# A change to a kernel

A Trainium2 kernel in Tile. Each change is traced through the code before it is run; then its result is given, and at the end why.

## The inputs

From the reference program:

~~~python
D_MODEL = 1024
BATCH = 1
SEQ = 2048
DEPTH = 1
CHUNK = 64
GMLP_BLOCK = 128
SB_QBLOCK = 128
MIX_WIDTH = D_MODEL
WIDTH_A = MIX_WIDTH // 2
WIDTH_B = MIX_WIDTH - WIDTH_A
HEAD_DIM = 64
HEADS_A = WIDTH_A // HEAD_DIM
HEADS_B = WIDTH_B // HEAD_DIM
IN_WIDTH = 3 * WIDTH_A + 4 * WIDTH_B
DEEPNORM_ALPHA = (2 * DEPTH) ** 0.25
DEEPNORM_BETA = (8 * DEPTH) ** -0.25
LN_EPS = 1e-5
kernel_name = "hybrid_gmlp_stickbreaking_deepnorm_adaln"
_first_inputs = setup_inputs
_narrow_inputs = setup_inputs
_drawn_inputs = setup_inputs
def setup_inputs(seed: int = 0) -> dict:
    key = jax.random.key(seed)
    ks = jax.random.split(key, 12)
    f32 = jnp.float32
    x = jax.random.normal(ks[0], (BATCH, SEQ, D_MODEL), f32)
    c = jax.random.normal(ks[1], (BATCH, D_MODEL), f32)
    w_ada = jax.random.normal(ks[2], (DEPTH, D_MODEL, 3 * D_MODEL), f32) * (0.1 * D_MODEL ** -0.5)
    b_ada = jax.random.normal(ks[3], (DEPTH, 3 * D_MODEL), f32) * 0.02
    w_in = jax.random.normal(ks[4], (DEPTH, D_MODEL, IN_WIDTH), f32) * D_MODEL ** -0.5
    ln_v_g = 1.0 + 0.02 * jax.random.normal(ks[5], (DEPTH, WIDTH_A), f32)
    ln_v_b = 0.02 * jax.random.normal(ks[6], (DEPTH, WIDTH_A), f32)
    w_spatial = jax.random.normal(ks[7], (DEPTH, HEADS_A, GMLP_BLOCK, GMLP_BLOCK), f32) * GMLP_BLOCK ** -0.5
    b_spatial = 1.0 + 0.02 * jax.random.normal(ks[8], (DEPTH, HEADS_A, GMLP_BLOCK), f32)
    w_out = jax.random.normal(ks[9], (DEPTH, MIX_WIDTH, D_MODEL), f32) * (MIX_WIDTH ** -0.5 * DEEPNORM_BETA)
    ln_g = 1.0 + 0.02 * jax.random.normal(ks[10], (DEPTH, D_MODEL), f32)
    ln_b = 0.02 * jax.random.normal(ks[11], (DEPTH, D_MODEL), f32)
    return {"x": x, "c": c, "w_ada": w_ada, "b_ada": b_ada, "w_in": w_in,
            "ln_v_g": ln_v_g, "ln_v_b": ln_v_b, "w_spatial": w_spatial, "b_spatial": b_spatial,
            "w_out": w_out, "ln_g": ln_g, "ln_b": ln_b}
def setup_inputs(seed=0):
    import zlib
    import numpy as np
    out = dict(_first_inputs(seed))
    spreads = {}
    factors = {'b_ada': 4.771,
     'ln_v_g': 8.0,
     'ln_v_b': 8.0,
     'b_spatial': 8.0,
     'ln_g': 2.923,
     'ln_b': 2.83}
    for name, (base, spread) in spreads.items():
        noise = np.random.default_rng([zlib.crc32(name.encode()), seed]).standard_normal(out[name].shape)
        drawn = base * np.exp(spread * noise) if base else spread * noise
        out[name] = __import__('jax').numpy.asarray(drawn.astype(out[name].dtype))
    for name, factor in factors.items():
        out[name] = (out[name] * factor).astype(out[name].dtype)
    return out
def setup_inputs(seed=0):
    out = dict(_narrow_inputs(seed))
    wider = {'ln_v_g': 6.09, 'ln_v_b': 5.61, 'b_spatial': 5.46, 'ln_g': 3.28, 'ln_b': 3.29}
    for name, times in wider.items():
        mean = out[name].mean()
        out[name] = (mean + times * (out[name] - mean)).astype(out[name].dtype)
    return out
def setup_inputs(seed=0):
    import zlib
    import numpy as np
    out = dict(_drawn_inputs(seed))
    spreads = {}
    factors = {}
    for name, (base, spread) in spreads.items():
        noise = np.random.default_rng([zlib.crc32(name.encode()), seed]).standard_normal(out[name].shape)
        drawn = base * np.exp(spread * noise) if base else spread * noise
        out[name] = __import__('jax').numpy.asarray(drawn.astype(out[name].dtype))
    for name, factor in factors.items():
        out[name] = (out[name] * factor).astype(out[name].dtype)
    return out
~~~

## The kernel

This version passes the check below.

~~~python
import math
from contextlib import ExitStack
import concourse.bass as bass
import concourse.tile as tile
from concourse import mybir
from concourse.masks import make_identity
from concourse._compat import with_exitstack
F32 = mybir.dt.float32
F32R = mybir.dt.float32r
AF = mybir.ActivationFunctionType
ALU = mybir.AluOpType
PSUM = bass.MemoryType.PSUM
DRAM = bass.MemoryType.DRAM
P = 128
D = 1024
S = 2048
NB = D // P
CH = 512
NC = S // CH
H = 8
HD = 64
WA = 512
EPS = 1e-5
ALPHA = 2.0 ** 0.25
GC2 = 1.0 / 0.044715
GSC = 2.0 * math.sqrt(2.0 / math.pi) * 0.044715
ZSC = 1.0 / math.sqrt(HD)
NEG = -(2.0 ** 100)
G_U, G_VA, G_ZA, G_Q, G_K, G_VB, G_ZB = range(7)
@with_exitstack
def layer_kernel(ctx: ExitStack, tc: tile.TileContext, x, c, w_ada, b_ada, w_in, ln_v_g, ln_v_b,
                 w_spatial, b_spatial, w_out, ln_g, ln_b, out):
    nc = tc.nc
    x = x[0]
    c = c[0]
    w_ada = w_ada[0]
    b_ada = b_ada[0]
    w_in = w_in[0]
    w_out = w_out[0]
    out = out[0]
    const = ctx.enter_context(tc.tile_pool(name="const", bufs=1))
    dram = ctx.enter_context(tc.tile_pool(name="dram", bufs=1, space=DRAM))
    k_d = [dram.tile([2, H, HD, CH], F32, name=f"k_d{i}") for i in range(NC)]
    q_d = [dram.tile([2, H, HD, CH], F32, name=f"q_d{i}") for i in range(NC)]
    v_d = [dram.tile([H, 4, P, P], F32, name=f"v_d{i}") for i in range(NC)]
    zb_d = [dram.tile([4, P, CH], F32, name=f"zb_d{i}") for i in range(NC)]
    ht_d = [dram.tile([NB, P, 2, CH], F32, name=f"ht_d{i}") for i in range(NC)]
    gm_d = [dram.tile([P, 4, WA], F32, name=f"gm_d{i}") for i in range(NC)]
    ma_d = [dram.tile([P, 2, 4, CH], F32, name=f"ma_d{i}") for i in range(NC)]
    mb_d = [dram.tile([P, 2, 4, CH], F32, name=f"mb_d{i}") for i in range(NC)]
    wo_d = dram.tile([NB, P, 2, D], F32, name="wo_d")
    store = nc.sync
    def split(hi, lo, src, eng=None):
        if eng == "act":
            nc.scalar.copy(hi, src)
        else:
            nc.vector.tensor_copy(hi, src)
        nc.vector.tensor_tensor(lo, src, hi.bitcast(F32), op=ALU.subtract)
    mhalf = const.tile([P, 1], F32, name="mhalf")
    nc.vector.memset(mhalf, -0.5)
    def rstd(dst, var):
        nc.gpsimd.tensor_scalar(dst, var, EPS, None, op0=ALU.add)
        nc.gpsimd.tensor_tensor(dst, dst, mhalf, op=ALU.pow)
    ident = const.tile([P, P], F32, name="ident")
    make_identity(nc, ident)
    ident_r = const.tile([P, P], F32R, name="ident_r")
    nc.vector.tensor_copy(ident_r, ident)
    ones = const.tile([P, P], F32, name="ones")
    nc.vector.memset(ones, 1.0)
    mask_f = const.tile([P, P], F32, name="mask_f")
    nc.gpsimd.memset(mask_f, 0.0)
    nc.gpsimd.affine_select(mask_f, mask_f, pattern=[[-1, P]], compare_op=ALU.is_gt, fill=NEG,
                            base=0, channel_multiplier=1)
    mask_r = const.tile([P, P], F32R, name="mask_r")
    nc.vector.tensor_copy(mask_r, mask_f)
    zero = const.tile([P, 1], F32, name="zero")
    nc.vector.memset(zero, 0.0)
    c_t = const.tile([P, NB], F32, name="c_t")
    nc.sync.dma_start(c_t, c.rearrange("(b p) -> p b", p=P))
    mod_t = const.tile([P, 2 * NB], F32, name="mod_t")
    right = ctx.enter_context(tc.tile_pool(name="right", bufs=1, side="right"))
    ps = ctx.enter_context(tc.tile_pool(name="ps", bufs=1, space=PSUM))
    def w8(nm, shape=(P, 4, 512), dt=F32R):
        return right.tile(list(shape), dt, tag="w", bufs=8, name=nm)
    def raw4(nm, shape=(P, 2, 512)):
        return right.tile(list(shape), F32, tag="raw", bufs=3, name=nm)
    def ht4(nm, shape=(P, 2, CH), dt=F32R):
        return right.tile(list(shape), dt, tag="ht", bufs=8, name=nm)
    def r2(nm, dt=F32, shape=(P, 512)):
        return right.tile(list(shape), dt, tag="t2", bufs=8, name=nm)
    def pj(nm, shape=(P, 512)):
        return ps.tile(list(shape), F32, tag="pj", bufs=2, name=nm)
    def tr(nm, shape=(P, 512)):
        return ps.tile(list(shape), F32, tag="tr", bufs=3, name=nm)
    def zt(nm):
        return ps.tile([P, 2, CH], F32, tag="z", bufs=1, name=nm)
    def load_quarter(ws, g, b2, nm):
        raw = raw4(f"raw_{nm}_{b2}")
        nc.sync.dma_start(raw, w_in[b2 * 256:(b2 + 1) * 256, g * 512:(g + 1) * 512]
                          .rearrange("(b p) n -> p b n", p=P))
        hi, lo = ws[b2 // 2]
        sl = slice(2 * (b2 % 2), 2 * (b2 % 2) + 2)
        split(hi[:, sl, :], lo[:, sl, :], raw, "act")
    def load_split(g, nm):
        ws = []
        for b4 in range(2):
            hi, lo = w8(f"wh_{nm}_{b4}"), w8(f"wl_{nm}_{b4}")
            ws.append((hi, lo))
            for b2 in (2 * b4, 2 * b4 + 1):
                load_quarter(ws, g, b2, nm)
        return ws
    def load_ht(ci, nm):
        hts = []
        for b in range(NB):
            ht = ht4(f"ht_{nm}_{ci}_{b}")
            nc.sync.dma_start(ht.bitcast(F32), ht_d[ci][b])
            hts.append(ht)
        return hts
    def proj_nat(acc, hts, ws, t):
        sl = slice(t * P, (t + 1) * P)
        for b in range(NB):
            hh, hl = hts[b][:, 0, sl], hts[b][:, 1, sl]
            wh, wl = ws[b // 4][0][:, b % 4, :], ws[b // 4][1][:, b % 4, :]
            nc.tensor.matmul(acc, hh, wh, start=(b == 0), stop=False)
            nc.tensor.matmul(acc, hh, wl, start=False, stop=False)
            nc.tensor.matmul(acc, hl, wh, start=False, stop=(b == NB - 1))
            yield 648
    def proj_tr(acc, hts, ws, m):
        sl = slice(m * P, (m + 1) * P)
        for b in range(NB):
            hh, hl = hts[b][:, 0, :], hts[b][:, 1, :]
            wh, wl = ws[b // 4][0][:, b % 4, sl], ws[b // 4][1][:, b % 4, sl]
            nc.tensor.matmul(acc, wh, hh, start=(b == 0), stop=False)
            nc.tensor.matmul(acc, wl, hh, start=False, stop=False)
            nc.tensor.matmul(acc, wh, hl, start=False, stop=(b == NB - 1))
            yield 648
    def silu(dst, src):
        nc.scalar.activation(dst, src, AF.Sigmoid)
        nc.vector.tensor_tensor(dst, src, dst, op=ALU.mult)
    def gelu(t, dst, src):
        nc.scalar.copy(dst, src)
        nc.scalar.activation(t, src, AF.Square)
        nc.vector.scalar_tensor_tensor(t, t, GC2, dst, op0=ALU.add, op1=ALU.mult)
        nc.scalar.activation(t, t, AF.Sigmoid, scale=GSC)
        nc.vector.tensor_tensor(dst, dst, t, op=ALU.mult)
    def store_heads(t2, eng, dst, src, nm):
        hi, lo = t2(f"eh_{nm}", F32R), t2(f"el_{nm}", F32R)
        split(hi, lo, src, "act")
        for i, e in enumerate((hi, lo)):
            eng.dma_start(dst[i], e.bitcast(F32))
    def run(gen):
        for _ in gen:
            pass
    with ExitStack() as sa:
        pa = sa.enter_context(tc.tile_pool(name="pa", bufs=1))
        gates = []
        def p2(nm, dt=F32):
            return pa.tile([P, CH], dt, tag="t2a", bufs=8, name=nm)
        bada_t = pa.tile([P, 2 * NB], F32, name="bada_t")
        nc.sync.dma_start(bada_t, b_ada[0:2 * D].rearrange("(b p) -> p b", p=P))
        def hta(nm, shape=(P, 2, CH), dt=F32R):
            return pa.tile(list(shape), dt, tag="hta", bufs=8, name=nm)
        def load_x(ci, b2):
            xt = pa.tile([P, 4, 256], F32, tag="xt", bufs=4, name=f"xt_{ci}_{b2}")
            nc.sync.dma_start(xt, x[ci * CH:(ci + 1) * CH, b2 * 256:(b2 + 1) * 256]
                              .rearrange("(t p) n -> p t n", p=P))
            return xt
        def turn_x(ci, b, xt):
            tp = tr(f"xT_{ci}_{b}")
            for t in range(4):
                nc.tensor.transpose(tp[:, t * P:(t + 1) * P], xt[:, t, (b % 2) * P:(b % 2 + 1) * P], ident)
            return tp
        def modulate(ci, b, tp):
            hf = p2(f"hf_{ci}_{b}")
            nc.scalar.activation(hf, tp, AF.Identity, bias=mod_t[:, b:b + 1], scale=mod_t[:, NB + b:NB + b + 1])
            ht = hta(f"hta_{ci}_{b}") if ci % 2 else ht4(f"hta_{ci}_{b}")
            split(ht[:, 0, :], ht[:, 1, :], hf, "act" if ci == 0 else None)
            if ci:
                nc.gpsimd.dma_start(ht_d[ci][b], ht.bitcast(F32))
            return ht
        def modulation(qd):
            macc = p2(f"macc_{qd}").rearrange("p (two n) -> p two n", two=2)
            for b2 in range(NB // 2):
                wt = hta(f"wada_{qd}_{b2}", (P, 2, 2, 256), F32)
                for i in range(2):
                    nc.sync.dma_start(wt[:, :, i, :], w_ada[b2 * 256:(b2 + 1) * 256,
                                                            i * D + qd * 256:i * D + (qd + 1) * 256]
                                      .rearrange("(b p) n -> p b n", p=P))
                for i in range(2):
                    b = 2 * b2 + i
                    if b == 0:
                        nc.vector.tensor_scalar(macc, wt[:, i], c_t[:, 0:1], None, op0=ALU.mult)
                    else:
                        nc.vector.scalar_tensor_tensor(macc, wt[:, i], c_t[:, b:b + 1], macc,
                                                       op0=ALU.mult, op1=ALU.add)
            return macc
        def modulation_sum(qd, macc):
            mod_ps = ps.tile([P, 4], F32, tag="tr", bufs=3, name=f"mod_ps_{qd}")
            for i in range(2):
                for j in range(2):
                    nc.tensor.matmul(mod_ps[:, 2 * i + j:2 * i + j + 1], macc[:, i, j * P:(j + 1) * P],
                                     ones[:, 0:1], start=True, stop=True)
            for i in range(2):
                cs = slice(i * NB + 2 * qd, i * NB + 2 * qd + 2)
                nc.vector.scalar_tensor_tensor(mod_t[:, cs], mod_ps[:, 2 * i:2 * i + 2], float(i), bada_t[:, cs],
                                               op0=ALU.add, op1=ALU.add)
        def make_gate():
            gacc = raw4("gacc", (P, D))
            for b in range(NB):
                wt = raw4(f"wgate_{b}", (P, D))
                nc.sync.dma_start(wt, w_ada[b * P:(b + 1) * P, 2 * D:3 * D])
                if b == 0:
                    nc.vector.tensor_scalar(gacc, wt, c_t[:, 0:1], None, op0=ALU.mult)
                else:
                    nc.vector.scalar_tensor_tensor(gacc, wt, c_t[:, b:b + 1], gacc, op0=ALU.mult, op1=ALU.add)
                if b % 2:
                    yield 0
            gate = raw4("gate", (P, D))
            gates.append(gate)
            bg = raw4("bgate", (P, D))
            nc.sync.dma_start(bg, b_ada[2 * D:3 * D].unsqueeze(0).broadcast_to([P, D]))
            yield 0
            for i in range(2):
                cs = slice(i * 512, (i + 1) * 512)
                gp = pj(f"gp_{i}")
                nc.tensor.matmul(gp, ones, gacc[:, cs], start=True, stop=True)
                nc.vector.scalar_tensor_tensor(gate[:, cs], gp, 1.0, bg[:, cs], op0=ALU.add, op1=ALU.add)
                yield 0
        def mm3(acc, hts, ws, b, m, tr_):
            sl = slice(m * P, (m + 1) * P)
            wh, wl = ws[b // 4][0][:, b % 4, :], ws[b // 4][1][:, b % 4, :]
            hh, hl = hts[b][:, 0, :], hts[b][:, 1, :]
            trip = ((wh[:, sl], hh), (wl[:, sl], hh), (wh[:, sl], hl)) if tr_ else \
                ((hh[:, sl], wh), (hh[:, sl], wl), (hl[:, sl], wh))
            for i, (l_, r_) in enumerate(trip):
                nc.tensor.matmul(acc, l_, r_, start=(b == 0 and i == 0), stop=(b == NB - 1 and i == 2))
        def put_k(ci, m, acc):
            store_heads(p2, nc.gpsimd, k_d[ci].rearrange("two (m h) d s -> two m (h d) s", h=2)[:, m], acc, f"k{ci}_{m}")
        def put_v(ci, m, acc):
            vt = pa.tile([P, H, 2, HD], F32R, tag="vt", bufs=2, name=f"vt_{ci}_{m}")
            split(vt[:, :, 0, :], vt[:, :, 1, :], acc.rearrange("p (h d) -> p h d", d=HD), "act")
            nc.gpsimd.dma_start(v_d[ci][:, m].rearrange("h p e -> p h e"),
                              vt.bitcast(F32).rearrange("p h two d -> p h (two d)"))
        w_k = [(w8(f"wh_k_{i}"), w8(f"wl_k_{i}")) for i in range(2)]
        w_v = [(w8(f"wh_v_{i}"), w8(f"wl_v_{i}")) for i in range(2)]
        with tc.manual_schedule(engines={mybir.EngineType.PE, mybir.EngineType.SP}):
            zacc = zt("acc0")
            accs = [(pj("pk_0_0"), w_k, 0, True), (pj("pk_0_1"), w_k, 1, True), (tr("pk_0_2"), w_k, 2, True),
                    (ps.tile([P, 512], F32, tag="pv", bufs=1, name="pk_0_3"), w_k, 3, True),
                    (zacc[:, 0, :], w_v, 0, False), (zacc[:, 1, :], w_v, 1, False)]
            hts = []
            for qd in range(4):
                macc = modulation(qd)
                xt = load_x(0, qd)
                load_quarter(w_k, G_K, qd, "k")
                load_quarter(w_v, G_VB, qd, "v")
                modulation_sum(qd, macc)
                for b in (2 * qd, 2 * qd + 1):
                    hts.append(modulate(0, b, turn_x(0, b, xt)))
                for b in (2 * qd, 2 * qd + 1):
                    for acc, ws, m, tr_ in accs:
                        mm3(acc, hts, ws, b, m, tr_)
            xnext = [load_x(1, b2) for b2 in range(NB // 2)]
            for b in range(NB):
                nc.gpsimd.dma_start(ht_d[0][b], hts[b].bitcast(F32))
            for m in range(4):
                put_k(0, m, accs[m][0])
            for m in range(2):
                put_v(0, m, accs[4 + m][0])
            nxt = []
            prep = make_gate()
            for ci in range(NC):
                steps = [(w_k, m, True) for m in range(4)] if ci else []
                steps += [(w_v, m, False) for m in range(0 if ci else 2, 4)]
                atoms = len(steps) * NB
                due = [atoms - 1 - (NB - 1 - b) * (3 if ci else 2) for b in range(NB)]
                xt = xnext if ci == 0 else [load_x(ci + 1, b2) for b2 in range(NB // 2)] if ci < NC - 1 else []
                for n, (ws, m, tr_) in enumerate(steps):
                    acc = pj(f"pkv_{ci}_{n}")
                    for b in range(NB):
                        mm3(acc, hts, ws, b, m, tr_)
                        while ci < NC - 1 and len(nxt) < NB and due[len(nxt)] <= n * NB + b:
                            bb = len(nxt)
                            nxt.append(modulate(ci + 1, bb, turn_x(ci + 1, bb, xt[bb // 2])))
                    (put_k if tr_ else put_v)(ci, m, acc)
                    if ci >= 1:
                        next(prep, None)
                    if ci == NC - 1 and n == 3:
                        w_q = load_split(G_Q, "q")
                hts, nxt = nxt, []
            run(prep)
            w_z = load_split(G_ZB, "z")
    at = ctx.enter_context(tc.tile_pool(name="at", bufs=1))
    def prep_out():
        for b in range(NB):
            raw = raw4(f"woraw_{b}", (P, D))
            nc.sync.dma_start(raw, w_out[b * P:(b + 1) * P, :])
            nc.vector.tensor_tensor(raw, raw, gates[0], op=ALU.mult)
            for i in range(2):
                cs = slice(i * 512, (i + 1) * 512)
                hi, lo = r2(f"woh_{b}_{i}", F32R), r2(f"wol_{b}_{i}", F32R)
                split(hi, lo, raw[:, cs], "act")
                nc.sync.dma_start(wo_d[b][:, 0, cs], hi.bitcast(F32))
                nc.sync.dma_start(wo_d[b][:, 1, cs], lo.bitcast(F32))
            yield 0
    prep = []
    def qz_chunk(ci):
        hts = load_ht(ci, "qz")
        for m in range(4):
            acc = pj(f"pq_{ci}_{m}")
            yield from proj_tr(acc, hts, w_q, m)
            store_heads(r2, store, q_d[ci].rearrange("two (m h) d s -> two m (h d) s", h=2)[:, m], acc, f"q{ci}_{m}")
        for m in range(4):
            acc = pj(f"pz_{ci}_{m}")
            yield from proj_tr(acc, hts, w_z, m)
            sg = r2(f"sz_{ci}_{m}")
            silu(sg, acc)
            store.dma_start(zb_d[ci][m], sg)
            if prep:
                yield next(prep[0], 0)
    waiting = []
    def later(ns, gen):
        waiting.append([ns, gen])
    def gmlp_v():
        w_va = load_split(G_VA, "va")
        ws = w8("ws", (P, 2, H, P))
        ws_raw = raw4("ws_raw", (P, H, P))
        nc.sync.dma_start(ws_raw, w_spatial[0].rearrange("h i j -> i h j"))
        ws_f = raw4("ws_f", (P, H, P))
        for g in range(2):
            tp = tr(f"wsT_{g}")
            for i in range(4):
                nc.tensor.transpose(tp[:, i * P:(i + 1) * P], ws_raw[:, 4 * g + i, :], ident)
            nc.scalar.copy(ws_f[:, 4 * g:4 * g + 4, :], tp.rearrange("p (a b) -> p a b", b=P))
            yield 900
        nc.vector.memset(ws_f[64:128, :, 0:64], 0.0)
        split(ws[:, 0], ws[:, 1], ws_f)
        bs_t = const.tile([P, H], F32, name="bs_t")
        nc.sync.dma_start(bs_t, b_spatial[0].rearrange("h i -> i h"))
        lvgb = raw4("lvgb", (P, 2, WA))
        nc.sync.dma_start(lvgb[:, 0, :], ln_v_g.broadcast_to([P, WA]))
        nc.sync.dma_start(lvgb[:, 1, :], ln_v_b.broadcast_to([P, WA]))
        for ci in range(NC):
            hts = load_ht(ci, "va")
            vh, vl = w8(f"vh_{ci}", (P, 4, WA)), w8(f"vl_{ci}", (P, 4, WA))
            for t in range(4):
                acc = pj(f"pva_{ci}_{t}")
                yield from proj_nat(acc, hts, w_va, t)
                gv = r2(f"gv_{ci}_{t}")
                gelu(r2(f"gt_{ci}_{t}"), gv, acc)
                st = const.tile([P, 6], F32, tag="st6", bufs=2, name=f"st_{ci}_{t}")
                nc.vector.bn_stats(st, gv)
                mv = const.tile([P, 2], F32, tag="mv", bufs=2, name=f"mv_{ci}_{t}")
                nc.vector.bn_aggr(mv, st)
                rs = const.tile([P, 1], F32, tag="rs", bufs=2, name=f"rs_{ci}_{t}")
                rstd(rs, mv[:, 1:2])
                nc.vector.scalar_tensor_tensor(gv, gv, mv[:, 0:1], lvgb[:, 0, :], op0=ALU.subtract, op1=ALU.mult)
                nc.vector.scalar_tensor_tensor(gv, gv, rs, lvgb[:, 1, :], op0=ALU.mult, op1=ALU.add)
                split(vh[:, t, :], vl[:, t, :], gv, "act")
            for hp in range(H // 2):
                later(9000 + 2000 * hp, mix(ci, hp, vh, vl, ws, bs_t))
    def mix(ci, hp, vh, vl, ws, bs_t):
        mp = pj(f"mp_{ci}_{hp}", (P, 2, 4, HD))
        mx = r2(f"mx_{ci}_{hp}", F32, (P, 4, P))
        for i in range(2):
            h = 2 * hp + i
            cs = slice(h * HD, (h + 1) * HD)
            nc.tensor.matmul(mp[:, i], ws[:, 0, h, :], vh[:, :, cs], start=True, stop=False)
            nc.tensor.matmul(mp[:, i], ws[:, 1, h, :], vh[:, :, cs], start=False, stop=False)
            nc.tensor.matmul(mp[:, i], ws[:, 0, h, :], vl[:, :, cs], start=False, stop=True)
        for i in range(2):
            h = 2 * hp + i
            nc.scalar.activation(mx[:, :, i * HD:(i + 1) * HD], mp[:, i], AF.Identity, bias=bs_t[:, h:h + 1])
        store.dma_start(gm_d[ci][:, :, hp * P:(hp + 1) * P], mx)
        yield 660
    def gmlp_uz():
        w_u = load_split(G_U, "u")
        w_za = load_split(G_ZA, "za")
        for ci in range(NC):
            hts = load_ht(ci, "uz")
            for ts in ((0, 1, 2, 3),) if ci in (0, NC - 1) else ((0, 1), (2, 3)):
                mxs = {}
                for t in ts:
                    mxs[t] = mx = r2(f"mxl_{ci}_{t}")
                    nc.sync.dma_start(mx, gm_d[ci][:, t, :])
                    acc = pj(f"pu_{ci}_{t}")
                    yield from proj_nat(acc, hts, w_u, t)
                    gu = r2(f"gu_{ci}_{t}")
                    gelu(r2(f"gtu_{ci}_{t}"), gu, acc)
                    nc.vector.tensor_tensor(mx, mx, gu, op=ALU.mult)
                for t, mx in mxs.items():
                    acc = pj(f"pza_{ci}_{t}")
                    yield from proj_nat(acc, hts, w_za, t)
                    sg = r2(f"sga_{ci}_{t}")
                    silu(sg, acc)
                    nc.vector.tensor_tensor(mx, mx, sg, op=ALU.mult)
                    oh, ol = r2(f"oh_{ci}_{t}", F32R), r2(f"ol_{ci}_{t}", F32R)
                    split(oh, ol, mx, "act")
                    later(8000, turn_a(ci, t, oh, ol))
    def turn_a(ci, t, oh, ol):
        for i, o_ in enumerate((oh, ol)):
            tp = tr(f"oT_{ci}_{t}_{i}", (P, 4, P))
            for m in range(4):
                nc.tensor.transpose(tp[:, m, :].bitcast(F32R), o_[:, m * P:(m + 1) * P], ident_r)
            ot = r2(f"oTs_{ci}_{t}_{i}", F32, (P, 4, P))
            nc.scalar.copy(ot, tp)
            store.dma_start(ma_d[ci][:, i, :, t * P:(t + 1) * P], ot)
            yield 224
    wo = []
    lgb = []
    def out_chunk(ci):
        if not wo:
            for b in range(NB):
                w = w8(f"wo_{b}", (P, 2, D))
                nc.sync.dma_start(w.bitcast(F32), wo_d[b])
                wo.append(w)
            for i, v in enumerate((ln_g, ln_b)):
                w = ht4(f"lgb_{i}", (P, D), F32)
                nc.sync.dma_start(w, v.broadcast_to([P, D]))
                lgb.append(w)
        for t in range(4):
            nm = f"{ci}_{t}"
            rows = slice(ci * CH + t * P, ci * CH + (t + 1) * P)
            mts = []
            for i in range(2):
                mt = ht4(f"mt_{nm}_{i}", (P, NB, P))
                for j, src in enumerate((ma_d, mb_d)):
                    nc.sync.dma_start(mt[:, 4 * j:4 * j + 4, :].bitcast(F32), src[ci][:, i, :, t * P:(t + 1) * P])
                mts.append(mt)
            xr = raw4(f"xr_{nm}", (P, D))
            nc.sync.dma_start(xr, x[rows, :])
            st = const.tile([P, 2, 6], F32, tag="st12", bufs=2, name=f"ost_{nm}")
            accs = [pj(f"po_{nm}_{i}") for i in range(2)]
            step = 4 if ci == 0 and t == 0 else NB
            for b0 in range(0, NB, step):
                for i in range(2):
                    acc, cs = accs[i], slice(i * 512, (i + 1) * 512)
                    for b in range(b0, b0 + step):
                        nc.tensor.matmul(acc, mts[0][:, b, :], wo[b][:, 0, cs], start=(b == 0), stop=False)
                        nc.tensor.matmul(acc, mts[0][:, b, :], wo[b][:, 1, cs], start=False, stop=False)
                        nc.tensor.matmul(acc, mts[1][:, b, :], wo[b][:, 0, cs], start=False, stop=(b == NB - 1))
                        yield 648
                    if b0 + step == NB:
                        nc.vector.scalar_tensor_tensor(xr[:, cs], xr[:, cs], ALPHA, acc, op0=ALU.mult, op1=ALU.add)
                        nc.vector.bn_stats(st[:, i, :], xr[:, cs])
            mv = const.tile([P, 2], F32, tag="mv", bufs=2, name=f"omv_{nm}")
            nc.vector.bn_aggr(mv, st)
            rs = const.tile([P, 1], F32, tag="rs", bufs=2, name=f"ors_{nm}")
            rstd(rs, mv[:, 1:2])
            nc.vector.scalar_tensor_tensor(xr, xr, mv[:, 0:1], lgb[0], op0=ALU.subtract, op1=ALU.mult)
            nc.vector.scalar_tensor_tensor(xr, xr, rs, lgb[1], op0=ALU.mult, op1=ALU.add)
            store.dma_start(out[rows, :], xr)
    def a2(nm, dt=F32):
        return at.tile([P, CH], dt, tag="t2", bufs=6, name=nm)
    class Head:
        def __init__(self, ci, h):
            self.k, self.v = {}, {}
            for s_ in range(ci, -1, -1):
                self.k[s_] = at.tile([P, CH], F32R, tag="ks", bufs=6, name=f"ks_{ci}_{h}_{s_}")
                for i in range(2):
                    nc.sync.dma_start(self.k[s_][i * HD:(i + 1) * HD].bitcast(F32), k_d[s_][i, h])
                if s_ == ci:
                    self.q = at.tile([P, 2, CH], F32R, tag="qt", bufs=2, name=f"qt_{ci}_{h}")
                    for i in range(2):
                        nc.sync.dma_start(self.q[i * HD:(i + 1) * HD].bitcast(F32), q_d[ci][:, h].rearrange("two d s -> d two s"))
                self.v[s_] = at.tile([P, 4, P], F32R, tag="vs", bufs=6, name=f"vs_{ci}_{h}_{s_}")
                nc.sync.dma_start(self.v[s_].bitcast(F32), v_d[s_][h].rearrange("b p e -> p b e"))
    heads, outs = {}, {}
    class Unit:
        def __init__(self, ci, h, g, s_, prev):
            self.ci, self.h, self.g, self.s, self.prev = ci, h, g, s_, prev
            self.nm = f"{ci}_{h}_{g}_{s_}"
            self.diag = s_ == ci
            self.wid = [P * (2 * g + 1), P * (2 * g + 2)] if self.diag else [CH, CH]
            self.size = sum(self.wid)
            self.rng = [(slice(j, j + 1), self.wid[j]) for j in range(2)] if self.diag else [(slice(0, 2), CH)]
            self.nkb = self.wid[1] // P
            self.j0 = [0 if (kb + 1) * P <= self.wid[0] else 1 for kb in range(self.nkb)]
        def load(self):
            if self.g == 0 and self.diag:
                heads[self.ci, self.h] = Head(self.ci, self.h)
        def scores(self):
            hd = heads[self.ci, self.h]
            z = zt(f"z_{self.nm}")
            for j in range(2):
                qs = slice((2 * self.g + j) * P, (2 * self.g + j + 1) * P)
                w_ = self.wid[j]
                nc.tensor.matmul(z[:, j, 0:w_], hd.q[:, 0, qs], hd.k[self.s][:, 0:w_], start=True, stop=False)
                nc.tensor.matmul(z[:, j, 0:w_], hd.q[:, 1, qs], hd.k[self.s][:, 0:w_], start=False,
                                 stop=not self.diag)
                if self.diag:
                    nc.tensor.matmul(z[:, j, w_ - P:w_], ident_r, mask_r, start=False, stop=True)
            self.kp = at.tile([P, 2, CH + 1], F32, tag="kp", bufs=2, name=f"kp_{self.nm}")
            self.sg = at.tile([P, 2, CH], F32, tag="sg", bufs=2, name=f"sg_{self.nm}")
            for js, w_ in self.rng:
                nc.scalar.activation(self.kp[:, js, 0:w_], z[:, js, 0:w_], AF.Sigmoid, scale=-ZSC)
            for js, w_ in self.rng:
                nc.scalar.activation(self.sg[:, js, 0:w_], z[:, js, 0:w_], AF.Sigmoid, scale=ZSC)
        def weights(self):
            kp, sg = self.kp, self.sg
            self.whi = at.tile([P, 2, CH], F32R, tag="whi", bufs=1, name=f"ahi_{self.nm}")
            self.wlo = at.tile([P, 2, CH], F32R, tag="wlo", bufs=1, name=f"alo_{self.nm}")
            if not self.diag:
                nc.gpsimd.tensor_copy(kp[:, :, CH:CH + 1], self.prev.kp[:, :, 0:1])
            for j in range(2):
                w_ = self.wid[j]
                if self.diag:
                    nc.gpsimd.memset(kp[:, j, w_:w_ + 1], 1.0)
                nc.vector.tensor_tensor_scan(kp[:, j, 0:w_][:, ::-1], kp[:, j, 0:w_][:, ::-1],
                                             zero.broadcast_to([P, w_]),
                                             1.0 if self.diag else self.prev.kp[:, j, 0:1],
                                             op0=ALU.mult, op1=ALU.add)
            for js, w_ in self.rng:
                nc.vector.tensor_tensor(sg[:, js, 0:w_], sg[:, js, 0:w_], kp[:, js, 1:w_ + 1], op=ALU.mult)
                split(self.whi[:, js, 0:w_], self.wlo[:, js, 0:w_], sg[:, js, 0:w_])
            self.wt = []
        def turn(self, i):
            src, tag = ((self.whi, "wth"), (self.wlo, "wtl"))[i]
            dst = at.tile([P, 4, 256], F32R, tag=tag, bufs=1, name=f"{tag}_{self.nm}")
            self.wt.append(dst)
            for k2 in range(self.nkb // 2):
                tp = tr(f"tr_{self.nm}_{tag}_{k2}", (P, 2, 256))
                for e in range(2):
                    kb = 2 * k2 + e
                    for j in range(self.j0[kb], 2):
                        nc.tensor.transpose(tp[:, e, j * P:(j + 1) * P].bitcast(F32R),
                                            src[:, j, kb * P:(kb + 1) * P], ident_r)
                if self.j0[2 * k2 + 1] == 0:
                    nc.scalar.copy(dst[:, 2 * k2:2 * k2 + 2, :], tp)
                else:
                    nc.scalar.copy(dst[:, 2 * k2, :], tp[:, 0])
                    nc.scalar.copy(dst[:, 2 * k2 + 1, P:256], tp[:, 1, P:256])
        def values(self):
            ci, h, g = self.ci, self.h, self.g
            hd = heads[ci, h]
            if self.diag:
                self.pv = ps.tile([P, 256], F32, tag="pv", bufs=1, name=f"pv_{ci}_{h}_{g}")
            else:
                self.pv = self.prev.pv
            for kb in range(self.nkb):
                cs = slice(self.j0[kb] * P, 256)
                nc.tensor.matmul(self.pv[:, cs], hd.v[self.s][:, kb, :], self.wt[0][:, kb, cs],
                                 start=self.diag and kb == 0, stop=False)
                nc.tensor.matmul(self.pv[:, cs], hd.v[self.s][:, kb, :], self.wt[1][:, kb, cs],
                                 start=False, stop=self.s == 0 and kb == self.nkb - 1)
            if self.s > 0:
                return
            m = h // 2
            if h % 2 == 0 and g == 0:
                outs[ci, m] = a2(f"ot_{ci}_{m}")
            o_t = outs[ci, m]
            hv = at.tile([HD, 256], F32, tag="hv", bufs=2, name=f"hv_{ci}_{h}_{g}")
            nc.scalar.copy(hv, self.pv[0:HD, :])
            r0 = HD * (h % 2)
            nc.vector.tensor_tensor(o_t[r0:r0 + HD, g * 256:(g + 1) * 256], self.pv[HD:P, :], hv, op=ALU.add)
            if h % 2 == 1 and g == 1:
                zb = a2(f"zb_{ci}_{m}")
                nc.sync.dma_start(zb, zb_d[ci][m])
                nc.vector.tensor_tensor(o_t, o_t, zb, op=ALU.mult)
                hi, lo = a2(f"mh_{ci}_{m}", F32R), a2(f"ml_{ci}_{m}", F32R)
                split(hi, lo, o_t)
                store.dma_start(mb_d[ci][:, 0, m, :], hi.bitcast(F32))
                store.dma_start(mb_d[ci][:, 1, m, :], lo.bitcast(F32))
    units = []
    for ci in range(NC):
        for h in range(H):
            for g in range(2):
                prev = None
                for s_ in range(ci, -1, -1):
                    prev = Unit(ci, h, g, s_, prev)
                    units.append(prev)
    total = [sum(u.size for u in units if u.ci == ci) for ci in range(NC)]
    done = set()
    def pieces():
        prep.append(prep_out())
        for ci in range(1, NC):
            yield from qz_chunk(ci)
            done.add(ci)
        yield from prep.pop()
        yield from gmlp_v()
        yield from gmlp_uz()
        for ci in range(NC - 1):
            yield from out_chunk(ci)
        done.add("all")
    def with_waiting(gen):
        for ns in gen:
            yield ns
            for w in waiting:
                w[0] -= ns
            for w in [w for w in waiting if w[0] <= 0]:
                waiting.remove(w)
                yield from w[1]
        while waiting:
            yield from waiting.pop(0)[1]
    stream = with_waiting(pieces())
    debt = [0.0]
    def fill(ns):
        debt[0] += ns
        while debt[0] > 0:
            step = next(stream, None)
            if step is None:
                return
            debt[0] -= step
    FILL = [43000.0, 86000.0, 166000.0, 229000.0]
    run(qz_chunk(0))
    n = len(units)
    load = [0.0] * (n + 2)
    for i, u in enumerate(units):
        for d, part in ((0, 0.25), (1, 0.5), (2, 0.25)):
            load[i + d] += FILL[u.ci] * u.size / total[u.ci] * part
    with tc.manual_schedule(engines={mybir.EngineType.PE}):
        for i in range(n + 2):
            for u in units[0:2] if i == 0 else units[i + 1:i + 2]:
                while u.ci > 0 and u.ci not in done:
                    fill(648)
                    debt[0] = 0.0
                u.load()
            f = load[i] / 3
            if 1 <= i < n + 1:
                units[i - 1].weights()
            if 2 <= i:
                units[i - 2].turn(0)
            fill(f)
            if 2 <= i:
                units[i - 2].turn(1)
            fill(f)
            if i < n:
                units[i].scores()
            fill(f)
            if 2 <= i:
                units[i - 2].values()
        run(stream)
        run(out_chunk(NC - 1))
_INS = ['x', 'c', 'w_ada', 'b_ada', 'w_in', 'ln_v_g', 'ln_v_b', 'w_spatial', 'b_spatial', 'w_out', 'ln_g', 'ln_b']
_OUTS = [((1, 2048, 1024), 'float32')]
def kernel(**inputs):
    import numpy as _np
    import concourse.bacc as _bacc
    import concourse.tile as _tile
    from concourse import mybir as _mybir
    from concourse.bass_utils import run_bass_kernel_spmd as _run
    nc = _bacc.Bacc("TRN2", target_bir_lowering=False, num_devices=1)
    arrays, args = {}, []
    for name in _INS:
        a = _np.ascontiguousarray(inputs[name])
        arrays[f"in_{name}_dram"] = a
        args.append(nc.dram_tensor(f"in_{name}_dram", a.shape, _mybir.dt.from_np(a.dtype), kind="ExternalInput").ap())
    for i, (shape, dtype) in enumerate(_OUTS):
        dt = _mybir.dt.from_np(_np.dtype(dtype))
        args.append(nc.dram_tensor(f"out_{i}_dram", shape, dt, kind="ExternalOutput").ap())
    with _tile.TileContext(nc) as tc:
        layer_kernel(tc, *args)
    r = _run(nc, [arrays], core_ids=[0])
    return r.results[0]["out_0_dram"]
~~~

## The check

Each version is built for the chip and then run in the instruction-level simulator with its race detector on. The run must end, and the outputs must be finite and agree with the reference within bounds. A version can fail by a data race, a semaphore race, a deadlock, NaN or inf, wrong values, a read of memory that it has not written, or a refusal by the build. The simulator fills memory that was never written with NaN and refuses most reads of bytes that still belong to an earlier tile. Tile gives a tile its slot at its first write; tiles of one tag take their slots in the order in which the code first writes them, while other ready work may be reordered; a deadlock over slots is found when the kernel is built.

## Change 1, to the kernel above

~~~diff
--- before.py
+++ after.py
@@ -116,24 +116,25 @@
             nc.sync.dma_start(ht.bitcast(F32), ht_d[ci][b])
             hts.append(ht)
         return hts
-    def proj_nat(acc, hts, ws, t):
-        sl = slice(t * P, (t + 1) * P)
-        for b in range(NB):
-            hh, hl = hts[b][:, 0, sl], hts[b][:, 1, sl]
-            wh, wl = ws[b // 4][0][:, b % 4, :], ws[b // 4][1][:, b % 4, :]
-            nc.tensor.matmul(acc, hh, wh, start=(b == 0), stop=False)
-            nc.tensor.matmul(acc, hh, wl, start=False, stop=False)
-            nc.tensor.matmul(acc, hl, wh, start=False, stop=(b == NB - 1))
-            yield 648
-    def proj_tr(acc, hts, ws, m):
+    def mm3(acc, hts, ws, b, m, chan):
         sl = slice(m * P, (m + 1) * P)
-        for b in range(NB):
-            hh, hl = hts[b][:, 0, :], hts[b][:, 1, :]
-            wh, wl = ws[b // 4][0][:, b % 4, sl], ws[b // 4][1][:, b % 4, sl]
-            nc.tensor.matmul(acc, wh, hh, start=(b == 0), stop=False)
-            nc.tensor.matmul(acc, wl, hh, start=False, stop=False)
-            nc.tensor.matmul(acc, wh, hl, start=False, stop=(b == NB - 1))
-            yield 648
+        wh, wl = ws[b // 4][0][:, b % 4, :], ws[b // 4][1][:, b % 4, :]
+        hh, hl = hts[b][:, 0, :], hts[b][:, 1, :]
+        if chan:
+            trip = ((wh[:, sl], hh), (wl[:, sl], hh), (wh[:, sl], hl))
+        else:
+            trip = ((hh[:, sl], wh), (hh[:, sl], wl), (hl[:, sl], wh))
+        for i, (l_, r_) in enumerate(trip):
+            nc.tensor.matmul(acc, l_, r_, start=(b == 0 and i == 0), stop=(b == NB - 1 and i == 2))
+    def project(hts, tiles, nm):
+        for group in (tiles[0:2], *([t] for t in tiles[2:])):
+            accs = [pj(f"{nm}_{t[1]}_{t[2]}_{i}") for i, t in enumerate(group)]
+            for b in range(NB):
+                for acc, (ws, m, chan, _) in zip(accs, group):
+                    mm3(acc, hts, ws, b, m, chan)
+                    yield 648
+            for acc, t in zip(accs, group):
+                t[3](acc)
     def silu(dst, src):
         nc.scalar.activation(dst, src, AF.Sigmoid)
         nc.vector.tensor_tensor(dst, src, dst, op=ALU.mult)
@@ -226,14 +227,6 @@
                 nc.tensor.matmul(gp, ones, gacc[:, cs], start=True, stop=True)
                 nc.vector.scalar_tensor_tensor(gate[:, cs], gp, 1.0, bg[:, cs], op0=ALU.add, op1=ALU.add)
                 yield 0
-        def mm3(acc, hts, ws, b, m, tr_):
-            sl = slice(m * P, (m + 1) * P)
-            wh, wl = ws[b // 4][0][:, b % 4, :], ws[b // 4][1][:, b % 4, :]
-            hh, hl = hts[b][:, 0, :], hts[b][:, 1, :]
-            trip = ((wh[:, sl], hh), (wl[:, sl], hh), (wh[:, sl], hl)) if tr_ else \
-                ((hh[:, sl], wh), (hh[:, sl], wl), (hl[:, sl], wh))
-            for i, (l_, r_) in enumerate(trip):
-                nc.tensor.matmul(acc, l_, r_, start=(b == 0 and i == 0), stop=(b == NB - 1 and i == 2))
         def put_k(ci, m, acc):
             store_heads(p2, nc.gpsimd, k_d[ci].rearrange("two (m h) d s -> two m (h d) s", h=2)[:, m], acc, f"k{ci}_{m}")
         def put_v(ci, m, acc):
@@ -305,18 +298,17 @@
             yield 0
     prep = []
     def qz_chunk(ci):
-        hts = load_ht(ci, "qz")
-        for m in range(4):
-            acc = pj(f"pq_{ci}_{m}")
-            yield from proj_tr(acc, hts, w_q, m)
+        def put_q(m, acc):
             store_heads(r2, store, q_d[ci].rearrange("two (m h) d s -> two m (h d) s", h=2)[:, m], acc, f"q{ci}_{m}")
-        for m in range(4):
-            acc = pj(f"pz_{ci}_{m}")
-            yield from proj_tr(acc, hts, w_z, m)
+        def put_z(m, acc):
             sg = r2(f"sz_{ci}_{m}")
             silu(sg, acc)
             store.dma_start(zb_d[ci][m], sg)
-            if prep:
+        tiles = [(w_q, m, True, lambda acc, m=m: put_q(m, acc)) for m in range(4)]
+        tiles += [(w_z, m, True, lambda acc, m=m: put_z(m, acc)) for m in range(4)]
+        for i, ns in enumerate(project(load_ht(ci, "qz"), tiles, f"pqz_{ci}")):
+            yield ns
+            if prep and i % 16 == 15:
                 yield next(prep[0], 0)
     waiting = []
     def later(ns, gen):
@@ -343,9 +335,7 @@
         for ci in range(NC):
             hts = load_ht(ci, "va")
             vh, vl = w8(f"vh_{ci}", (P, 4, WA)), w8(f"vl_{ci}", (P, 4, WA))
-            for t in range(4):
-                acc = pj(f"pva_{ci}_{t}")
-                yield from proj_nat(acc, hts, w_va, t)
+            def put_v(t, acc):
                 gv = r2(f"gv_{ci}_{t}")
                 gelu(r2(f"gt_{ci}_{t}"), gv, acc)
                 st = const.tile([P, 6], F32, tag="st6", bufs=2, name=f"st_{ci}_{t}")
@@ -357,6 +347,7 @@
                 nc.vector.scalar_tensor_tensor(gv, gv, mv[:, 0:1], lvgb[:, 0, :], op0=ALU.subtract, op1=ALU.mult)
                 nc.vector.scalar_tensor_tensor(gv, gv, rs, lvgb[:, 1, :], op0=ALU.mult, op1=ALU.add)
                 split(vh[:, t, :], vl[:, t, :], gv, "act")
+            yield from project(hts, [(w_va, t, False, lambda acc, t=t: put_v(t, acc)) for t in range(4)], f"pva_{ci}")
             for hp in range(H // 2):
                 later(9000 + 2000 * hp, mix(ci, hp, vh, vl, ws, bs_t))
     def mix(ci, hp, vh, vl, ws, bs_t):
@@ -378,25 +369,25 @@
         w_za = load_split(G_ZA, "za")
         for ci in range(NC):
             hts = load_ht(ci, "uz")
-            for ts in ((0, 1, 2, 3),) if ci in (0, NC - 1) else ((0, 1), (2, 3)):
-                mxs = {}
-                for t in ts:
-                    mxs[t] = mx = r2(f"mxl_{ci}_{t}")
-                    nc.sync.dma_start(mx, gm_d[ci][:, t, :])
-                    acc = pj(f"pu_{ci}_{t}")
-                    yield from proj_nat(acc, hts, w_u, t)
-                    gu = r2(f"gu_{ci}_{t}")
-                    gelu(r2(f"gtu_{ci}_{t}"), gu, acc)
-                    nc.vector.tensor_tensor(mx, mx, gu, op=ALU.mult)
-                for t, mx in mxs.items():
-                    acc = pj(f"pza_{ci}_{t}")
-                    yield from proj_nat(acc, hts, w_za, t)
-                    sg = r2(f"sga_{ci}_{t}")
-                    silu(sg, acc)
-                    nc.vector.tensor_tensor(mx, mx, sg, op=ALU.mult)
-                    oh, ol = r2(f"oh_{ci}_{t}", F32R), r2(f"ol_{ci}_{t}", F32R)
-                    split(oh, ol, mx, "act")
-                    later(8000, turn_a(ci, t, oh, ol))
+            mxs = {}
+            def put_u(t, acc):
+                mxs[t] = mx = r2(f"mxl_{ci}_{t}")
+                nc.sync.dma_start(mx, gm_d[ci][:, t, :])
+                gu = r2(f"gu_{ci}_{t}")
+                gelu(r2(f"gtu_{ci}_{t}"), gu, acc)
+                nc.vector.tensor_tensor(mx, mx, gu, op=ALU.mult)
+            def put_za(t, acc):
+                mx = mxs[t]
+                sg = r2(f"sga_{ci}_{t}")
+                silu(sg, acc)
+                nc.vector.tensor_tensor(mx, mx, sg, op=ALU.mult)
+                oh, ol = r2(f"oh_{ci}_{t}", F32R), r2(f"ol_{ci}_{t}", F32R)
+                split(oh, ol, mx, "act")
+                later(8000, turn_a(ci, t, oh, ol))
+            u = [(w_u, t, False, lambda acc, t=t: put_u(t, acc)) for t in range(4)]
+            za = [(w_za, t, False, lambda acc, t=t: put_za(t, acc)) for t in range(4)]
+            tiles = u + za if ci in (0, NC - 1) else u[0:2] + za[0:2] + u[2:4] + za[2:4]
+            yield from project(hts, tiles, f"puz_{ci}")
     def turn_a(ci, t, oh, ol):
         for i, o_ in enumerate((oh, ol)):
             tp = tr(f"oT_{ci}_{t}_{i}", (P, 4, P))
~~~

### Trace

1. Hunks in order.
- Hunk 1: `proj_nat` and `proj_tr` go. `mm3` moves to the outer scope with its last parameter renamed `chan`. New `project` makes one or two `pj` PSUM tiles per group and yields 648 after each three-matmul step.
- Hunk 2: the local `mm3` in the first phase goes.
- Hunk 3: `qz_chunk` builds eight tiles, with `put_q` and `put_z` as evacuations; `prep` is stepped on `i % 16 == 15`.
- Hunks 4 and 5: `gmlp_v` gets a `put_v` closure and one `project` call of four tiles; `later(9000 + 2000 * hp, mix(...))` is kept.
- Hunk 6: `gmlp_uz` gets `put_u`, `put_za` and one `project` call of eight tiles. The `mxl` tile and its load move to after the accumulation.
- Tags touched include `pj` (bufs=2), `t2` of `right` (bufs=8), `ht`, `raw`.

2. Does the moved `mm3` compute the same products? For `chan` true the triples are (wh, hh), (wl, hh), (wh, hl), as `proj_tr` had. For false they are (hh, wh), (hh, wl), (hl, wh), as `proj_nat` had. `start` is true only at b=0, i=0 and `stop` only at b=7, i=2. The first-phase calls pass `tr_` by position, so the rename is harmless. The name is bound before the first phase calls it.

3. Is interleaving two accumulation groups safe for the written-bits? Each `pj` tile is [128, 512] fp32, 2048 bytes, one whole bank. The Trainium skill's PSUM page says a first matmul clears the bits of its own 2 KiB bank only. The two accumulators sit in two banks, so the start of the second leaves the first's bits alone.

4. `qz_chunk`, by hand. `tiles[0:2]` is q0, q1; `accs` takes both `pj` slots; 16 yields follow (b=0 acc 0, b=0 acc 1, ..., b=7 acc 1). Then `t[3](acc)` evacuates both. The other six tiles run alone, eight yields each, 64 yields in all. `prep` is stepped at i = 15, 31, 47, 63, four times, as after each z tile before. At i=15 the pair is complete but not yet evacuated; `prep_out` uses `raw` and `t2` and no PSUM, and the evacuations of q0 and q1 do not depend on PE work behind it. Units inserted by `fill` use tags `z`, `tr` and `pv`, never `pj`. So nothing else asks for `pj` during this pair.

5. Closures. `m=m` and `t=t` are bound as defaults. `ci`, `vh`, `vl` and `mxs` are read from the enclosing scope, but `yield from project(...)` finishes within the iteration that set them. No late-binding fault.

6. Tile names: `pqz_0_0_True_0` arises for q0 and, from z0 alone in its group, again with `i`=0. The printed lines do not show whether the builder accepts a repeated name; this is left open and not used as a finding.

7. Who else uses `pj` while a pair is open? `mix` does: `mp = pj(f"mp_{ci}_{hp}", (P, 2, 4, HD))`. It is queued by `later` and is run by `with_waiting` between any two yields of the stream. So the question is when it comes due.
- `gmlp_v`, ci=0: `project` completes, then `later` queues 9000, 11000, 13000 and 15000 ns.
- ci=1: the first group is tiles t=0 and t=1. Both first matmuls, at b=0, take the two `pj` slots.
- Each resumption runs `w[0] -= ns` with ns = 648. After 13 yields the first entry stands at 9000 − 8424 = 576. After the 14th it stands at 9000 − 9072 = −72, which is due.
- The 14th yield follows b=6 of acc 1. Still to come are b=7 of acc 0 and b=7 of acc 1, and then both calls `t[3](acc)`.

8. What happens at that point? `yield from w[1]` traces `mix(0, 0)`: its first write is `nc.tensor.matmul(mp[:, i], ws[:, 0, h, :], vh[:, :, cs], start=True, stop=False)`. Both slots of `pj` belong to accumulators whose last matmuls and only readers (`gelu` in `put_v`) come later in the code. A slot for `mp` needs one of them released. Release needs the b=7 matmuls on PE, then the reads by ScalarE.

9. Could the scheduler move the b=7 matmuls ahead of `mix`? The whole of `fill` and `run(stream)` lies under `with tc.manual_schedule(engines={mybir.EngineType.PE})`, which keeps PE in written order; `gmlp_v` is only ever advanced there, since only `run(qz_chunk(0))` precedes that block and does not touch `stream`. Thus PE holds the `mp` matmul ahead of b=7, and the `mp` matmul waits for b=7. That is a cycle.

10. Was the cycle present before? The old `proj_nat` kept one `pj` tile open, so `mix` found the other slot, whose earlier owner's matmuls were complete. `out_chunk` already opened two `pj` tiles, but there the only late generators left are `turn_a`, which uses `tr`; the last `mix` is due within 15000 ns, inside `gmlp_uz`. The pair in `gmlp_v` is what makes the clash.

11. Other places. ci=2 and ci=3 of `gmlp_v` repeat the count. The ci=3 entries fall in `gmlp_uz` ci=0, whose first pair u0, u1 again has the 14th yield inside it. The entries of 11000, 13000 and 15000 come due at yields 17, 21 and 24, in the single-tile group, where one slot is free once the pair is evacuated.

12. `gmlp_uz` otherwise: `mxl` is written by a DMA from `gm_d[ci]`, which `mix` stored earlier in code. In ci=0, four `mxl` tiles stay live beside `gu` and `gtu`, at most six of eight `t2` slots, and `turn_a` needs only `tr` and one more. `later(8000, turn_a...)` may land in a later pair, but takes `tr`, not `pj`.

13. Weighing: arithmetic, addresses and written-bits hold. The certain fault is the third `pj` request at the 14th step of the first pair in `gmlp_v` ci=1, on PE in fixed order with two slots. It does not depend on timing, because the insertion point is set while tracing. The forecast is a deadlock over slots, found when the kernel is built; the repeated tile name is a small outside chance of another refusal.

Verdict before the run: it deadlocks (chance of passing: 4 in 100).

### Result

The version deadlocked.

~~~text
DeadlockException: Deadlock detected!
Tile raw_u_2_7979 (needed by I-7980, InstDMACopy from kernel.py::99) is waiting for a slot of tag 'raw' of pool 'right' (bufs=3); all of that tag's slots are held by lvgb_5549, raw_u_0_7969, raw_u_1_7973.
Tile ht_va_2_0_6736 (needed by I-6737, InstDMACopy from kernel.py::116) is waiting for a slot of tag 'ht' of pool 'right' (bufs=8); all of that tag's slots are held by ht_va_1_0_6097, ht_va_1_1_6099, ht_va_1_2_6101, ht_va_1_3_6103, ht_va_1_4_6105, ht_va_1_5_6107, ht_va_1_6_6109, ht_va_1_7_6111.
Tile ks_2_3_2_7190 (needed by I-7191, InstDMACopy from kernel.py::452) is waiting for a slot of tag 'ks' of pool 'at' (bufs=6); all of that tag's slots are held by ks_2_1_0_6145, ks_2_1_1_6140, ks_2_1_2_6132, ks_2_2_0_6661, ks_2_2_1_6656, ks_2_2_2_6648.
Tile qt_2_3_7193 (needed by I-7194, InstDMACopy from kernel.py::456) is waiting for a slot of tag 'qt' of pool 'at' (bufs=2); all of that tag's slots are held by qt_2_1_6135, qt_2_2_6651.
Tile vs_2_2_0_6664 (needed by I-6665, InstDMACopy from kernel.py::458) is waiting for a slot of tag 'vs' of pool 'at' (bufs=6); all of that tag's slots are held by vs_2_0_0_5615, vs_2_1_0_6148, vs_2_1_1_6143, vs_2_1_2_6138, vs_2_2_1_6659, vs_2_2_2_6654.
Tile mp_0_0_6343 (needed by I-6345, InstMatmult from kernel.py::359) is waiting for a slot of tag 'pj' of pool 'ps' (bufs=2); all of that tag's slots are held by pva_1_0_False_0_6115, pva_1_1_False_1_6116.
Tile ahi_2_1_0_1_6368 (needed by I-6374, InstTensorCopy from kernel.py::57) is waiting for a slot of tag 'whi' of pool 'at' (bufs=1); all of that tag's slots are held by ahi_2_1_0_2_6290.
If the tiles on a line above must be live at the same time, raise bufs= for their tag or give some of them another tag.
  line 642, in kernel: with _tile.TileContext(nc) as tc:
~~~

## Trying a fix

Steps 7 to 9 found this: `mp_0_0` waits for a `pj` slot while `pva_1_0_False_0` and `pva_1_1_False_1` hold both, with PE order fixed. A repair can give `mp` a slot outside `pj`; `tr` also serves the pair in `gmlp_uz` and keeps both pairs interleaved.

~~~diff
--- before.py
+++ after.py
@@ -352,5 +352,5 @@
                 later(9000 + 2000 * hp, mix(ci, hp, vh, vl, ws, bs_t))
     def mix(ci, hp, vh, vl, ws, bs_t):
-        mp = pj(f"mp_{ci}_{hp}", (P, 2, 4, HD))
+        mp = tr(f"mp_{ci}_{hp}", (P, 2, 4, HD))
         mx = r2(f"mx_{ci}_{hp}", F32, (P, 4, P))
         for i in range(2):
~~~

Every `tr` tile is written and fully read before the code asks for the next, so `mp` waits only on earlier work. It fills 2048 bytes, one bank, and PSUM stays at 2 + 3 + 2 + 1 = 8 banks. The `t2` count stays within eight, and `vl_1` still waits only for `mix(0, 3)`, due at yield 24, as before. The remaining risk is a slot wait that the first deadlock hid. Chance of passing: 90 in 100.

The patched version passed the check.

The run confirms that a slot outside `pj` ends the deadlock, with both pairs in `gmlp_v` and `gmlp_uz` still interleaved; it was not run on a chip. The patch cures the fault and adds no order to the pairs. It gives up only the separation of `mp` from the three `tr` slots. "Every `tr` tile is written and fully read" is false for `pk_0_2`, which stays open across the first phase's `xT` tiles; that phase ends before any `mix`.

## Why change 1 failed

The rule comes from the code and the message: at most two `pj` tiles can be live, and with PE held to written order a third request cannot be placed ahead of the matmuls that complete the two holders. Before the change `proj_nat` kept one accumulator open, so `mix` found the other slot.

On a chip. The build stops while the instructions are being ordered, so no program exists and nothing reaches a chip.

The trace in hindsight. Steps 7 to 9 decided it. The recount holds: 9000 falls due at yield 14, and 11000, 13000 and 15000 at 17, 21 and 24.

Step 12 is false in "at most six of eight": in ci=0, while `ol` of t=1 is written, `mx` of t=1, 2, 3 and `oh`, `ol` of t=0 and t=1 are live, which is seven; it still fits.

Step 4 is false in "Units inserted by `fill`": `fill` advances the stream between units.

Step 6's doubt is settled: the patched version keeps the name formula and passed. Step 11's second clash, in `gmlp_uz` ci=0, was not seen by itself, as the build stopped at the first; the patched version keeps that pair and passed with `mp` in `tr`.

To carry over. When a change keeps more accumulators of one PSUM tag open across generator yields, count that tag's slots against every deferred generator that can be resumed between those yields, working out from the countdown the exact step at which it comes due under a fixed PE order.
